# A change to a kernel

A Trainium2 kernel in raw Bass. Each change is traced through the code before it is run; then its result is given, and at the end why.

## The inputs

From the reference program:

~~~python
D_MODEL = 1024
BATCH = 1
SEQ = 512
DEPTH = 2
D_FF = 2816
MLSTM_HEADS = 4
MLSTM_HEAD_DIM = 64
MLSTM_WIDTH = MLSTM_HEADS * MLSTM_HEAD_DIM
MLSTM_CHUNK = 64
SSM_HEADS = 8
SSM_HEAD_DIM = 64
SSM_WIDTH = SSM_HEADS * SSM_HEAD_DIM
SSM_STATE = 128
SSM_GROUPS = 2
SSM_CONV = 4
SSM_CONV_DIM = SSM_WIDTH + 2 * SSM_GROUPS * SSM_STATE
SSM_CHUNK = 128
DIFF_HEADS = 4
DIFF_QK_DIM = 32
DIFF_V_DIM = 64
DIFF_WIDTH = DIFF_HEADS * DIFF_V_DIM
Q_BLOCK = 128
REL_BUCKETS = 32
REL_MAX_DIST = 128
D_MIX = MLSTM_WIDTH + SSM_WIDTH + DIFF_WIDTH
IN_SPLIT_SIZES = (MLSTM_WIDTH, MLSTM_WIDTH, MLSTM_WIDTH, MLSTM_WIDTH, MLSTM_HEADS, MLSTM_HEADS,
                  SSM_WIDTH, SSM_CONV_DIM, SSM_HEADS,
                  2 * DIFF_HEADS * DIFF_QK_DIM, 2 * DIFF_HEADS * DIFF_QK_DIM, DIFF_WIDTH)
D_IN = sum(IN_SPLIT_SIZES)
NORM_EPS = 1e-6
DEPTH_2 = 1
GRID_W = 64
CTX_LEN = 256
MIX_WIDTH = D_MODEL
DN_WIDTH = MIX_WIDTH // 2
DN_HEADS = 4
DN_HEAD_DIM = DN_WIDTH // DN_HEADS
def setup_inputs(seed=0):
    out = dict(first_inputs(seed))
    for name, value in second_inputs(seed + 1).items():
        if name != "x":
            out[name + "_2"] = value
    return out
def setup_inputs(seed=0):
    import zlib
    import numpy as np
    out = dict(_drawn_inputs(seed))
    spreads = {}
    factors = {'ssm_conv_b': 5.277,
     'ctx_2': 6.973,
     'c_ctx_2': 8.0,
     'b_mod_2': 8.0,
     'norm1_2': 8.0,
     'norm2_2': 8.0,
     'a_log_2': 3.73,
     'dn_norm_2': 8.0,
     'pool_scale_2': 4.297,
     'norm_f_2': 2.827}
    for name, (base, spread) in spreads.items():
        noise = np.random.default_rng([zlib.crc32(name.encode()), seed]).standard_normal(out[name].shape)
        drawn = base * np.exp(spread * noise) if base else spread * noise
        out[name] = __import__('jax').numpy.asarray(drawn.astype(out[name].dtype))
    for name, factor in factors.items():
        out[name] = (out[name] * factor).astype(out[name].dtype)
    return out
~~~

## The kernel

This version passes the check below. Parts that the changes do not touch are left out, as marked.

~~~python
import math
import numpy as np
import concourse.bass as bass
import concourse.mybir as mybir
from concourse.alu_op_type import AluOpType as ALU
F32 = mybir.dt.float32
FR = mybir.dt.float32r
U32 = mybir.dt.uint32
ACT = mybir.ActivationFunctionType
AX = mybir.AxisListType.X
T = 512
D = 1024
FF = 2816
# ... lines 14 to 19 left out
SLOT = 2048
CONSTS = ["ident", "one", "b32", "GT", "LE", "LT", "GE", "NEGU", "I2"]
def const_arrays():
    p = np.arange(128)[:, None]
    j = np.arange(128)[None, :]
    c = {
        "ident": p == j, "one": np.ones((128, 128)), "b32": (p // 32 == j // 32) / 32.0,
        "GT": p > j, "LE": p <= j, "LT": p < j, "GE": p >= j,
        "NEGU": np.where(p <= j, 0.0, BIG), "I2": p % 64 == j % 64,
    }
    k = np.concatenate([np.asarray(c[n], np.float32) for n in CONSTS], 1)
    sel = np.zeros((4, 4, 128), np.float32)
    for h in range(4):
        sel[h, h] = 1.0
    rel = 511 - np.arange(640)
    n = np.maximum(rel, 0)
    nf = np.maximum(n, 1).astype(np.float32)
    large = 16 + (np.log(nf / np.float32(16)) / np.float32(np.log(8.0)) * np.float32(16)).astype(np.int32)
# ... lines 38 to 44 stand in the diff
            return np.clip(q - w // 2, 0, m), np.clip(q - w // 2 + w, 0, m)
        lr, hr = bounds(8)
        lc, hc = bounds(64)
# ... lines 48 to 57 stand in the diff
ROWS = [(f"{n}{l}", w) for l in range(2) for n, w in
        (("gb_", 64), ("al_", 32), ("D_", 8), ("lam_", 128))] + [
    ("al2", 8), ("dtb2", 8), ("dn", 128)]
def offsets(spec):
    out, at = {}, 0
# ... lines 63 to 66 left out
class Count:
    def __init__(self, nc, name, k):
        self.sem, self.n, self.value, self.k = nc.alloc_semaphore(name), 0, {}, k
    def tick(self, key, by=1):
        self.n += by
        assert self.value.setdefault(key, self.n) == self.n, key
        return self.sem, by
    def at(self, key):
        return self.sem, (self.value.get(key, 1) if self.k.counting else self.value[key])
class Part:
    def __init__(self, count, name):
        self.count, self.name = count, name
    def tick(self, key, by=1):
        return self.count.tick((self.name, key), by)
    def at(self, key):
        return self.count.at((self.name, key))
# ... lines 83 to 85 left out
    def wait_ge(self, *points):
        for sem, v in points:
            if self.seen.get(sem.name, 0) < v:
                self.seen[sem.name] = v
                self.h.wait_ge(sem, v)
# ... lines 91 to 93 left out
class Ring:
    def __init__(self, k, name, slots, before=None):
        self.slots, self.count, self.released = slots, 0, {}
        self.landed = [k.count(f"{name}{i}") for i in range(len(slots))]
        self.before = before or {}
# ... lines 99 to 105 left out
    def free(self, e, n):
        i = self.place(n)
        if n >= len(self.slots):
            for c, key in self.released.get(self.last(n), ()):
                e.wait_ge(c.at(key))
        else:
            for c, key in self.before.get(i, ()):
                e.wait_ge(c.at(key))
    def load(self, e, n, src, w=SLOT):
# ... lines 115 to 117 left out
    def at(self, n):
        return self.landed[self.place(n)].at(n)
    def slot(self, n, w=SLOT):
        return self.slots[self.place(n)][:, 0:w]
class Once(Ring):
# ... lines 123 to 131 left out
    def load(self, e, n, src):
        i, c = self.place(n), 0
        self.free(e, n)
        for part in self.slots[i]:
            w = part.shape[1]
            e.h.dma_start(part, src[:, c:c + w]).then_inc(*self.landed[i].tick(n if c + w == SLOT else (n, c), 16))
            c += w
    def chunk(self, n, c):
        for part in self.slots[self.place(n)]:
# ... lines 141 to 143 left out
def mm(e, out, l, r, start=True, stop=True):
    return e.h.matmul(out, l, r, start=start, stop=stop)
# ... lines 146 to 149 left out
def tt(e, out, a, b, op):
    return e.h.tensor_tensor(out, a, b, op)
def ts(e, out, a, s1, op0, s2=None, op1=None):
    if op1 is None:
        return e.h.tensor_scalar(out, a, s1, None, op0)
    return e.h.tensor_scalar(out, a, s1, s2, op0, op1)
def stt(e, out, a, s, b, op0, op1):
    return e.h.scalar_tensor_tensor(out, a, s, b, op0, op1)
# ... lines 158 to 161 left out
def v3(ap, a):
    return ap.rearrange("p (a b) -> p a b", a=a)
def v4(ap, a, b):
    return ap.rearrange("p (a b c) -> p a b c", a=a, b=b)
# ... lines 166 to 175 left out
class Kernel:
    def __init__(self, nc, A, out_x):
        self.nc, self.A, self.out_x, self.counting = nc, A, out_x, True
# ... lines 179 to 181 left out
        self.bank = [nc.alloc_psum_tensor(f"ps{i}", [128, 512], F32) for i in range(8)]
        al = self.al
        self.ring = Ring(self, "w_landed", [al(SLOT) for _ in range(NSLOT)])
        self.kst = al(128 * len(CONSTS))
        self.K = {n: self.kst[:, i * 128:(i + 1) * 128] for i, n in enumerate(CONSTS)}
        self.CO = {n: i * 128 for i, n in enumerate(CONSTS)}
        self.sel = al(512)
# ... lines 189 to 202 left out
        self.b4f = al(2048)
# ... lines 204 to 216 left out
    def count(self, name):
        if name not in self.counts:
            self.counts[name] = Count(self.nc, name, self)
        return self.counts[name]
    def at(self, a, n, dt=F32):
        h = self.nc.alloc_sbuf_tensor_at(f"b{self.nbuf}", [128, n], dt, offset=MEM_AT + 4 * a)
        self.nbuf += 1
        self.where[h.name] = a
        return h[:, :]
# ... lines 226 to 232 left out
    def reset(self, to=None):
        self.top = self.base if to is None else to
    def fr(self, ap):
        return self.at(self.where[ap.tensor.name] + ap.offset, ap.shape[1], FR)
# ... lines 237 to 239 left out
    def col(self, n, i=0, w=1):
        return self.cols[:, self.coff[n][0] + i:self.coff[n][0] + i + w]
# ... lines 242 to 248 left out
class Stage:
    def __init__(self, k, kind, name):
        self.k, self.name = k, name
        self.P, self.S, self.V, self.G = (Part(k.count(f"{kind}_{n}"), name) for n in ("sums", "acts", "vecs", "pools"))
# ... lines 253 to 256 left out
    def enter(self, e):
        for c, key in self.before.ends:
            e.wait_ge(c.at(key))
    def sp(self, e):
        pass
    def pool(self, e):
        pass
class Item:
    def __init__(self, kind, n, half, src, tag, nf=8):
        self.kind, self.n, self.half, self.src, self.tag, self.nf = kind, n, half, src, tag, nf
class Dense(Stage):
    after, presplit = None, False
    def units(self):
        fr, region = self.k.fr, self.k.units
        self.uhi = [fr(region[:, 2048 * i:2048 * i + 1024]) for i in range(3)]
        self.ulo = [fr(region[:, 2048 * i + 1024:2048 * i + 2048]) for i in range(3)]
    def add(self, kind, src, w, tag, nf=8):
        n = self.k.ring.reserve(1)
        for half in range(2):
# ... lines 276 to 286 left out
    def first(self):
# ... lines 288 to 291 left out
        it = self.items[i]
        if it.half == 0:
            self.k.ring.load(e, it.n, *it.src)
    def views(self, i):
        it, u = self.items[i], (self.g0 + i) % 3
        slot = self.k.ring.slot(it.n, it.src[1])
# ... lines 298 to 306 left out
        it = self.items[i]
        return self.P.at(("sum", i + 1 if it.kind == "tok" and it.half == 0 else i))
    def split_act(self, e, i):
        hi, lo, src = self.views(i)
        e.wait_ge(self.k.ring.at(self.items[i].n))
# ... lines 312 to 317 left out
    def split_lo(self, e, i):
        hi, lo, src = self.views(i)
        e.wait_ge(self.S.at(("hi", i)))
        tt(e, lo, src, hi.bitcast(F32), ALU.subtract).then_inc(*self.lower(i).tick(("lo", i)))
# ... lines 322 to 329 left out
    def fm_pe(self, e, i, bank, n, src, ready, order=range(8)):
        hi, lo, _ = self.views(i)
# ... lines 332 to 337 left out
    def tok_pe(self, e, i, bank, src, ready, tiles=(0, 1)):
        half = self.items[i].half
        w = [self.views(j) for j in (i - half, i - half + 1)]
        for t in [2 * half + j for j in tiles]:
            c = slice(t * 128, t * 128 + 128)
            for k in range(8):
                hi, lo, _ = w[k // 4]
# ... lines 345 to 379 left out
    def norm_dve(self, e, bank, n):
        r = self.k.ms[:, 0:n // 128]
        e.wait_ge(self.P.at("norm"))
        ts(e, r, bank[:, 0:n // 128], 1.0 / D, ALU.mult, EPS, ALU.add).then_inc(*self.V.tick("mean"))
# ... lines 384 to 391 left out
    def scale_act(self, e, bank, n, dst, full=None):
# ... lines 393 to 400 left out
    def scale_dve(self, e, n, src, dst, scale_col, shift_col=None, full=None, behind=()):
        r = self.rstd[:, 0:n]
        e.wait_ge(self.S.at("rstd"))
        for k in range(9):
# ... lines 405 to 414 left out
            if k:
                j = k - 1
                e.wait_ge(self.S.at(("nhi", j)))
                tt(e, dst(j)[1], self.norm_tmp(j, n, full), dst(j)[0].bitcast(F32), ALU.subtract).then_inc(
# ... lines 419 to 447 left out
class Begin(Dense):
    def __init__(self, k):
        super().__init__(k, "begin", "start")
        self.items = []
        self.dma = {n: k.count(f"in_{n}") for n in ("cols", "k_const")}
# ... lines 453 to 458 left out
    def act(self, e):
        k, A, after = self.k, self.k.A, self.after
        e.h.dma_start(k.cols, A["cols"]).then_inc(*self.dma["cols"].tick(0, 16))
# ... lines 462 to 476 left out
        k, after = self.k, self.after
# ... lines 478 to 487 left out
class Modulation(Stage):
# ... lines 489 to 491 left out
        self.oh, self.rb, self.neg = al(640), al(4), al(640)
# ... lines 493 to 495 left out
        self.dma = {n: k.count(f"in_{n}") for n in ("k_oh", "rel_bias", "k_neg", "smallw", "k_sel", "rows", "F_out", "bias", "crow")}
# ... lines 497 to 509 left out
    def sp(self, e, name, i):
        k, A = self.k, self.k.A
# ... lines 512 to 524 left out
        k, B = self.k, self.k.bank
# ... lines 526 to 537 left out
    def act(self, e, name, i):
        k, A = self.k, self.k.A
# ... lines 540 to 589 left out
    def pool(self, e, name, i):
        k = self.k
        if name == "relout":
            e.wait_ge(self.V.at(("F", 1, 3)))
            e.h.dma_start(k.Fd.ap().rearrange("h p x -> p h x"), self.F).then_inc(*self.dma["F_out"].tick(0, 16))
            e.wait_ge(self.dma["F_out"].at(0))
            src = bass.AP(tensor=k.Fd, offset=127, ap=[[639, 128], [128 * 640, 4], [1, 512]])
            e.h.dma_start(k.bias4, src).then_inc(*self.dma["bias"].tick(0, 16))
        elif name == "MOD":
            self.consts(e)
# ... lines 600 to 664 left out
class Delta(Stage):
    SETUP = ("soft", "beta", "decay", "cum", "first")
    NAMES = ("ex", "kk", "tr", "lev0", "lev1", "lev2", "lev3", "lev4", "lev5", "Y", "off", "wu", "wS", "state")
    def __init__(self, k, name, nt, kT, Kt, Vt, qT, ab, O, groups, parts, al, host=None):
        super().__init__(k, "delta", name)
        self.ready, self.after = host is None, None
# ... lines 671 to 675 left out
        part = lambda a: [a[:, 128 * q:128 * q + 128] for q in range(m)]
# ... lines 677 to 685 left out
        self.B = k.bank[8 - m:]
# ... lines 687 to 718 left out
    def pool(self, e, *step):
        return self.pool_step(e, *step) if step else self.run(e, self.pool_step, self.after and self.after.early_pool)
# ... lines 721 to 725 left out
    def tile(self, step, j):
        return step if j < 4 else self.nt - 1 - step
# ... lines 728 to 731 left out
    def cs(self, step, j):
        return slice(self.tile(step, j) * 128, self.tile(step, j) * 128 + 128)
    def half(self, j):
        return (0, 64) if j < 4 else (64, 0)
    def pe_step(self, e, name, r):
        k, P, S, V, G, K = self.k, self.P, self.S, self.V, self.G, self.k.K
        nt, n8 = self.nt, 8 * self.nt
        s, J = self.rounds[r]
        R = (slice(0, 64), slice(64, 128))
# ... lines 741 to 841 left out
    def pair_pe(self, e, lev, s, pair):
        P, S, V = self.P, self.S, self.V
        R = (slice(0, 64), slice(64, 128))
        (L, M), (B, C) = ([x[j % self.m] for j in pair] for x in (self.LB, self.B))
# ... lines 846 to 862 left out
        k, P, S, V = self.k, self.P, self.S, self.V
# ... lines 864 to 922 left out
    def weights(self, e, r, j, part):
        K, s = self.k.K, self.rounds[r][0]
# ... lines 925 to 928 left out
    def dve_step(self, e, name, r):
        k, P, S, V, G, K = self.k, self.P, self.S, self.V, self.G, self.k.K
# ... lines 931 to 966 left out
        for j in J if name not in self.SETUP else ():
# ... lines 968 to 983 left out
            elif name[:3] == "lev" and (q % 2 or name != "lev0"):
                lev, T = int(name[3]), self.LB[q][:, 128:192]
# ... lines 986 to 998 left out
                    e.h.tensor_copy(self.TT[q][0:64, 0:64], B[0:64, 128:192]).then_inc(*V.tick((s, j, "T", 6)))
# ... lines 1000 to 1026 left out
        k, S, G = self.k, self.S, self.G
# ... lines 1028 to 1054 left out
class Context(Conv):
# ... lines 1056 to 1070 left out
        self.dma = k.count("in_ctx")
# ... lines 1072 to 1091 left out
        src, dst = (self.kT, self.Kt) if m < 2 else (self.vT, self.Vt)
# ... lines 1093 to 1095 left out
    def pool(self, e, name, i):
        pass
    def pe(self, e, name, i):
        k, P, S, V, B = self.k, self.P, self.S, self.V, self.k.bank
# ... lines 1100 to 1118 left out
        elif name == "turn":
            e.wait_ge(S.at(("raw", 7)), V.at(("cmean", 0)), V.at(("cfin", 3)))
            src, _ = self.turn(i)
# ... lines 1122 to 1126 left out
        k, P, S, V, B = self.k, self.P, self.S, self.V, self.k.bank
# ... lines 1128 to 1146 left out
        k, P, S, V, B = self.k, self.P, self.S, self.V, self.k.bank
# ... lines 1148 to 1175 left out
class FFN(Dense):
# ... lines 1177 to 1185 left out
        self.items, self.nt = [], 4
# ... lines 1187 to 1227 left out
    def pool(self, e):
        for name, i in self.steps():
            if name == "guest":
                self.guest.pool(e, *i)
            elif name == "nsplit":
                self.after.split_pool(e, i)
        yield
# ... lines 1235 to 1268 left out
    def pe(self, e):
        k, P, S, V = self.k, self.P, self.S, self.V
        for name, i in self.steps():
# ... lines 1272 to 1277 left out
            elif name == "sum":
# ... lines 1279 to 1290 left out
                else:
                    grp = it.tag[1]
                    hi, lo, _ = self.views(i)
# ... lines 1294 to 1301 left out
        k, P, S, V = self.k, self.P, self.S, self.V
# ... lines 1303 to 1336 left out
        k, P, S, V = self.k, self.P, self.S, self.V
# ... lines 1338 to 1380 left out
class Mixer(Dense):
# ... lines 1382 to 1384 left out
    def __init__(self, k, l):
# ... lines 1386 to 1400 left out
        cut = lambda at, n: r[:, at:at + n]
# ... lines 1402 to 1421 left out
        self.items = []
        win = k.A["win"][l]
        for kind, name, first, n in (("fm", "xbc", 2, 4), ("fm", "qk", 0, 2), ("tok", "V1", 8, 1), ("fm", "dqk", 6, 2),
                                     ("tok", "dv", 12, 1), ("tok", "z", 10, 2), ("tok", "mo", 9, 1)):
            for i in range(n):
                self.add(kind, win[first + i], SLOT, (name, i))
        self.np = len(self.items)
        for blk in range(4):
# ... lines 1430 to 1433 left out
    def out_pe(self, e, j, places):
# ... lines 1435 to 1437 left out
        hi, lo, _ = self.views(i)
# ... lines 1439 to 1456 left out
    def raw_pe(self, e, i, blocks):
        hi, lo, _ = self.views(i)
# ... lines 1459 to 1486 left out
    THIRDS = ((0, 4, 10, 16), (0, 5, 11, 16))
# ... lines 1488 to 1595 left out
    def put(self, i):
        kind, blk, half = self.items[i].tag
# ... lines 1598 to 1624 left out
    def pe(self, e):
        k, P, S, V, G, K, B = self.k, self.P, self.S, self.V, self.G, self.k.K, self.k.bank
# ... lines 1627 to 1793 left out
    def third_pe(self, e, i, m):
        half = self.items[i].half
# ... lines 1796 to 1798 left out
        cut = self.THIRDS[half]
        for n in range(cut[m], cut[m + 1]):
            t, c = n // 8, n % 8
            j = i - half + c // 4
            hi, lo, _ = self.views(j)
# ... lines 1804 to 1810 left out
        k, P, S, V, B = self.k, self.P, self.S, self.V, self.k.bank
# ... lines 1812 to 1844 left out
        P, S, V, B = self.P, self.S, self.V, self.k.bank
# ... lines 1846 to 1863 left out
        P, S, V, B = self.P, self.S, self.V, self.k.bank
# ... lines 1865 to 1884 left out
    def act(self, e):
        k, P, S, V, G, B = self.k, self.P, self.S, self.V, self.G, self.k.bank
        self.enter(e)
        for name, i in self.steps():
# ... lines 1889 to 2037 left out
            elif name == "parts":
                e.wait_ge(P.at(("turn", {0: 1, 6: 7}.get(i, i))))
                act(e, self.op(i)[0], B[self.turn_bank(i)][:, :], ACT.Copy, scale=k.col(f"yw_{self.l}", i)).then_inc(
                    *S.tick(("yhi", i)))
            yield
    def tap_act(self, e, n):
# ... lines 2044 to 2048 left out
        act(e, self.cvt[n % 4], self.xbc[:, n, 0:512], ACT.Identity, k.col(f"cb_{self.l}", n), k.cols[:, w:w + 1]).then_inc(
# ... lines 2050 to 2059 left out
    def dve(self, e):
        k, P, S, V, K, B, G = self.k, self.P, self.S, self.V, self.k.K, self.k.bank, self.G
        self.enter(e)
        for name, i in self.steps():
# ... lines 2064 to 2108 left out
            elif name == "mA":
                h = i
                e.wait_ge(P.at(("pv", h - 2)) if h >= 2 else P.at(("ssd", 7)), V.at(("Es", 7, 3)))
                for s in range(4):
# ... lines 2113 to 2118 left out
                    tt(e, self.dg[x], B[7][:, s0:s0 + 128], K["NEGU"], ALU.add).then_inc(*V.tick(("dg", h, s)))
# ... lines 2120 to 2132 left out
            elif name == "dsum":
                e.wait_ge(P.at(("dsum", i)))
                ts(e, self.dcol[:, 16 * i:16 * i + 16], B[6 if i < 3 else 7][:, 0:16], EPS, ALU.add).then_inc(*V.tick(("dmean", i)))
# ... lines 2136 to 2150 left out
            elif name == "sA":
# ... lines 2152 to 2160 left out
                tt(e, v3(self.dg2[x], 4), v3(B[2 + x][:, :], 4), K["NEGU"].unsqueeze(1).to_broadcast([128, 4, 128]),
                   ALU.subtract).then_inc(*V.tick(("dg2", h)))
# ... lines 2163 to 2174 left out
            elif name == "sroot":
                ms = self.sms
                e.wait_ge(S.at(("ssq", 1, 3)))
                ts(e, ms, ms, 1.0 / 256, ALU.mult, EPS, ALU.add).then_inc(*V.tick("smean"))
                e.wait_ge(V.at("smean"))
                e.h.reciprocal(ms, ms).then_inc(*V.tick("srec"))
            elif name == "snorm":
                g = i
                e.wait_ge(S.at("srs"))
                for t in range(4):
                    y, c = self.Yg(t, g), 4 * g + t
                    ts(e, y, y, self.sms[:, c:c + 1], ALU.mult).then_inc(*V.tick(("snorm", t, g)))
            elif name == "parts":
                e.wait_ge(P.at(("turn", i)), S.at(("yhi", i)))
                stt(e, self.op(i)[1], B[self.turn_bank(i)][:, :], k.col(f"yw_{self.l}", i), self.op(i)[0].bitcast(F32), ALU.mult,
                    ALU.subtract).then_inc(*V.tick(("ylo", i)))
            yield
    def rms_dve(self, e, i, Y, ms, which, there):
        V, S, l = self.V, self.S, self.l
# ... lines 2194 to 2198 left out
        if i == 4:
# ... lines 2200 to 2202 left out
            ts(e, ms, ms, 1.0 / 64, ALU.mult, EPS, ALU.add).then_inc(*V.tick((which, "mean")))
# ... lines 2204 to 2215 left out
    def pool(self, e):
        k, V, G, S = self.k, self.V, self.G, self.S
        self.enter(e)
        for name, i in self.steps():
# ... lines 2220 to 2223 left out
            elif name == "gates":
# ... lines 2225 to 2230 left out
                ts(e, self.u1, self.e1, 1.0, ALU.add).then_inc(*G.tick("gu"))
                e.wait_ge(G.at("gu"))
                ts(e, self.d1, self.u1, -1.0, ALU.add).then_inc(*G.tick("gd"))
                e.wait_ge(G.at("gd"))
                tt(e, self.e1, self.e1, self.d1, ALU.subtract).then_inc(*G.tick("ge"))
                ts(e, self.SPx, self.SPx, 0.0, ALU.max).then_inc(*G.tick("relu"))
# ... lines 2237 to 2246 left out
                ts(e, self.X[:, :, 4:12], self.X[:, :, 4:12], -1.0, ALU.mult).then_inc(*G.tick("X"))
            elif name == "cum":
                e.wait_ge(S.at("Bg"))
                tt(e, self.cc, self.G1[:, :, 0:4], self.Bg, ALU.subtract).then_inc(*G.tick("cc"))
# ... lines 2251 to 2272 left out
        k, S, V = self.k, self.S, self.V
# ... lines 2274 to 2281 left out
        S, V = self.S, self.V
# ... lines 2283 to 2285 left out
    def gate_dve(self, e, name):
        k, P, S, V, B = self.k, self.P, self.S, self.V, self.k.bank
# ... lines 2288 to 2293 left out
        elif name == "mt":
# ... lines 2295 to 2302 left out
            tt(e, lam[:, 4:5], lam[:, 2:3], lam[:, 3:4], ALU.subtract).then_inc(*V.tick("lamdiff"))
            e.wait_ge(V.at("lamdiff"))
            ts(e, lam[:, 5:6], lam[:, 4:5], self.lam_init, ALU.add).then_inc(*V.tick("lam"))
class Mixer2(Conv):
    def __init__(self, k):
# ... lines 2308 to 2313 left out
        self.gate, self.ab = v3(al(2048), 4), v3(al(64), 4)
        vTf, tmpf = al(2048), al(2048)
        self.vT = self.O = v3(vTf, 4)
        self.poolT = v3(tmpf, 4)
# ... lines 2318 to 2330 stand in the diff
                          (8, "ut"), (9, "ut")):
            self.add("fm" if kind == "fm" else "tok", w[blk], SLOT, (kind, blk))
# ... lines 2333 to 2338 stand in the diff
            self.load_sp(e, i)
        for g in range(4):
            self.k.ring.load(e, self.nbox + g, self.k.A["k_box"][g])
        yield
    def steps(self):
        yield from self.first()
        yield "norm", 0
        pend, fin = [], []
        for i, it in enumerate(self.items):
            late = it.kind == "tok" and it.half
# ... lines 2349 to 2371 left out
            if it.tag[0] == "fm":
# ... lines 2373 to 2375 left out
                if self.scale(c) is not None:
# ... lines 2377 to 2385 left out
        for g in range(4):
            yield "box", g
# ... lines 2388 to 2390 left out
    def conv_of(self, i):
        it = self.items[i]
        return 2 * it.tag[1] + it.half
    def tok_to(self, i):
# ... lines 2395 to 2400 stand in the diff
        return [src[:, i, t * 128:t * 128 + 128] for i in range(4)], dst[:, t, :]
    def pe(self, e):
        k, P, S, V, B = self.k, self.P, self.S, self.V, self.k.bank
        self.enter(e)
        for name, i in self.steps():
# ... lines 2406 to 2409 left out
            elif name == "sum" and i > 1:
# ... lines 2411 to 2416 left out
                else:
                    old = [j for j in range(i) if self.items[j].kind == "tok" and self.items[j].half == it.half]
                    if old:
                        e.wait_ge(S.at(("tok", old[-1])))
# ... lines 2421 to 2436 left out
            elif name == "turn":
                if i < 4:
                    e.wait_ge(S.at(("tok", len(self.items) - 1)))
# ... lines 2440 to 2443 left out
                src, _ = self.turn(i)
                for c in range(4):
                    e.wait_ge(self.conv_done(4 + 4 * (i // 4) + c))
                    p = k.tr(e, B[i % 6][:, c * 128:c * 128 + 128], src[c])
# ... lines 2448 to 2463 stand in the diff
                e.wait_ge(S.at(("mT", i)), self.dma.at(0))
                if i >= 2:
                    e.wait_ge(V.at(("pool", i - 2)))
                mm(e, B[b][:, :], self.poolw[:, i * 128:i * 128 + 128], self.mT[:, i, :]).then_inc(*P.tick(("pool", i)))
            yield
    def pair_pe(self, e):
# ... lines 2470 to 2472 left out
        for c in range(8):
            e.wait_ge(self.V.at(("h", c)))
            for i in range(2):
                hi, lo, _ = w[i]
                p = mm3(e, self.k.bank[4 + i][:, :], (hi[:, c, :], lo[:, c, :]), self.hp(c), c == 0, c == 7)
                if c == 7:
                    p.then_inc(*self.P.tick(("sum", i)))
    def act(self, e):
# ... lines 2481 to 2486 stand in the diff
            elif name == "norm":
                self.split_act(e, 2)
                self.norm_act(e, B[7], 512)
# ... lines 2490 to 2494 left out
            elif name == "sum":
# ... lines 2496 to 2499 left out
                else:
                    e.wait_ge(P.at(("sum", i)))
                    half = 0.5 if it.tag[0] == "gate" else 1.0
                    act(e, self.tok_to(i), v3(B[it.half][:, :], 2), ACT.Copy, scale=half).then_inc(*S.tick(("tok", i)))
# ... lines 2504 to 2507 left out
            elif name == "gate":
                e.wait_ge(S.at(("tok", self.last_gate - 1 + i // 2)), P.at("small_tr"))
# ... lines 2510 to 2515 left out
            elif name == "box":
                e.wait_ge(P.at(("box", i)), V.at(("conv", 11, 3)))
                e.h.copy(self.mT[:, i, :], B[2 * (i % 2)][:, :]).then_inc(*S.tick(("mT", i)))
            yield
    def dve(self, e):
        k, P, S, V, B = self.k, self.P, self.S, self.V, self.k.bank
# ... lines 2522 to 2524 left out
        for name, i in self.steps():
            if name == "split":
                self.split_dve(e, i)
            elif name == "norm":
# ... lines 2529 to 2531 left out
                for c in range(9):
# ... lines 2533 to 2537 left out
                    if c:
                        hi, lo = self.hp(c - 1)
                        e.wait_ge(S.at(("nhi", c - 1)))
                        stt(e, lo, k.two[(c - 1) % 2], k.MOD[:, c - 1, 0:1], hi.bitcast(F32), ALU.add, ALU.subtract).then_inc(
# ... lines 2542 to 2561 left out
                e.wait_ge(P.at(("turn", i)))
                e.h.tensor_copy(self.turn(i)[1], B[i % 6][:, :]).then_inc(*V.tick(("turn", i)))
            elif name == "O":
                e.wait_ge(P.at(("turn", 7)))
# ... lines 2566 to 2573 stand in the diff
        super().__init__(k, "outb", "outb")
        self.m, self.nt, self.delta = m, 4, delta
        self.ms = k.oms
        at = k.where[m.O.tensor.name]
# ... lines 2578 to 2581 left out
        self.dma = k.count("in_router")
        tail = k.at(k.where[k.sw.tensor.name], 1024)
        cut = lambda a: [k.fr(a[:, 512 * i:512 * i + 512]) for i in range(a.shape[1] // 512)]
        self.ohi = cut(k.hTf[:, 1024:3072]) + cut(m.qkf[:, 2048:4096])
        self.olo = cut(m.qkf[:, 0:2048]) + cut(k.hTf[:, 0:1024]) + cut(tail)
        self.units()
        self.items = []
        for blk in range(4):
            self.add("fm", k.A["wout2"][0, blk], SLOT, ("out", blk))
# ... lines 2591 to 2622 left out
    def mean_dve(self, e, t):
# ... lines 2624 to 2626 left out
        ts(e, ms, ms, 1.0 / 128, ALU.mult, EPS, ALU.add).then_inc(*self.V.tick(("mean", t)))
# ... lines 2628 to 2639 left out
    def early_act(self, e, name, i):
# ... lines 2641 to 2646 left out
        elif name == "pool":
            e.wait_ge(self.delta.P.at((3, self.delta.rounds[3][1][-1], "kk")))
            e.h.copy(self.op(4 + i)[0], self.m.poolT[:, i, :]).then_inc(*self.S.tick(("yhi", 4 + i)))
# ... lines 2650 to 2654 left out
    def early_pool(self, e, name, i):
# ... lines 2656 to 2662 left out
        elif name == "pool":
            e.wait_ge(self.V.at(("normed", 11)), self.S.at(("yhi", 4 + i)))
            tt(e, self.op(4 + i)[1], self.m.poolT[:, i, :], self.op(4 + i)[0].bitcast(F32), ALU.subtract).then_inc(
                *self.G.tick(("ylo", 4 + i)))
    def part_pe(self, e, i, order, start, stop):
        hi, lo, _ = self.views(i)
# ... lines 2669 to 2676 left out
    def pe(self, e):
        k, P, S, V, B = self.k, self.P, self.S, self.V, self.k.bank
# ... lines 2679 to 2688 left out
        for i in range(8):
# ... lines 2690 to 2692 left out
            if i == 1:
                e.wait_ge(V.at("wsum"))
                mm(e, B[7][:, 0:16], k.K["one"], self.wsum).then_inc(*P.tick("base"))
# ... lines 2696 to 2704 left out
    def act(self, e):
        k, P, S, V, B = self.k, self.P, self.S, self.V, self.k.bank
# ... lines 2707 to 2711 left out
        e.h.dma_start(self.wr, v3(k.A["smallw"][:, 384:512], 8)).then_inc(*self.dma.tick(0, 16))
# ... lines 2713 to 2724 left out
    def dve(self, e):
        k, P, S, V, B = self.k, self.P, self.S, self.V, self.k.bank
# ... lines 2727 to 2730 left out
        for c in range(4):
            e.wait_ge(S.at(("yhi", c)))
            tt(e, self.op(c)[1], B[c][:, :], self.op(c)[0].bitcast(F32), ALU.subtract).then_inc(*V.tick(("ylo", c)))
        for i in range(8):
# ... lines 2735 to 2740 left out
            if i == 0:
                e.wait_ge(self.dma.at(0))
# ... lines 2743 to 2751 left out
class Experts(Dense):
# ... lines 2753 to 2755 left out
        at = k.where[k.units.tensor.name]
# ... lines 2757 to 2778 left out
        self.oh = [k.fr(x) for x in k.two]
        self.xt = [self.xe, later_a[:, 0:1024], later_b[:, 0:1024], later_b[:, 1024:2048]]
        self.rows = [later_a[:, 1024:1536], later_a[:, 1536:2048], k.two[0], self.iot]
        half = lambda a: [a[:, 0:SLOT], a[:, SLOT:2 * SLOT]]
# ... lines 2783 to 2789 left out
        self.dma = {n: k.count(f"d_{n}") for n in ("h",)}
        self.gat = [k.count(f"gather{i}") for i in range(8)]
        self.ring = Once(k, "e_landed", self.slots, (8, 15, 16))
# ... lines 2793 to 2799 left out
        self.ring.before[7] = [(self.before.G, ("gate", 3))]
        self.ring.before[8] = [(self.before.V, ("normed", 15))]
# ... lines 2802 to 2804 left out
        self.ring.before[13] = self.ring.before[14] = self.ring.before[15] = [(self.before.P, ("sum", 7))]
        self.ring.before[16] = [(self.P, ("ht", 7))]
        self.ring.before[17] = self.ring.before[18] = self.ring.before[19] = [(self.gat[0], 0)]
# ... lines 2808 to 2823 left out
    def wide_pe(self, e, pr, m, bank, src, halves=(0, 1)):
        for kh in halves:
            n = 24 * pr + 4 * m + 2 * kh
            e.wait_ge(self.ring.at(n), self.ring.at(n + 1))
# ... lines 2828 to 2845 left out
    def y_pe(self, e, pr):
        P, V = self.P, self.V
        for c in range(8):
            e.wait_ge(V.at(("ye", pr, 1)), V.at(("oh", pr)))
# ... lines 2850 to 2855 left out
            mm(e, b[:, :], self.ylo[:, f], self.oh[pr % 2], False, True).then_inc(*P.tick(("y", pr, c)))
# ... lines 2857 to 2875 left out
        S, V = self.S, self.V
# ... lines 2877 to 2889 left out
        k, P, S, V, B = self.k, self.P, self.S, self.V, self.k.bank
# ... lines 2891 to 2902 left out
        for src, rev, b, name in ((self.vals, self.rev[:, 64:128], 0, "vT"), (self.idxf, self.rev[:, 0:64], 2, "ixT")):
# ... lines 2904 to 2957 left out
    def act(self, e):
        k, P, S, V, B = self.k, self.P, self.S, self.V, self.k.bank
# ... lines 2960 to 2970 left out
        for pr in range(8):
            x = pr % 2
            for h in range(2):
# ... lines 2974 to 2977 left out
                if pr == 7 and h == 0:
                    e.wait_ge(V.at(("oh", 7)))
# ... lines 2980 to 3022 left out
    def final_mean(self, e, g):
        V = self.V
# ... lines 3025 to 3028 left out
        ts(e, m, m, 1.0 / D, ALU.mult, EPS, ALU.add).then_inc(*V.tick(("mean", g)))
        e.wait_ge(V.at(("mean", g)))
        e.h.reciprocal(m, m).then_inc(*V.tick(("recip", g)))
    def final_dve(self, e):
        P, S, V, B = self.P, self.S, self.V, self.k.bank
        for h in range(2):
# ... lines 3035 to 3042 left out
            tt(e, self.ylo[:, cs], t, self.yhi[:, cs].bitcast(F32), ALU.subtract).then_inc(*V.tick(("ylo", h)))
# ... lines 3044 to 3060 left out
    def xT_dve(self, e, pr):
        P, V = self.P, self.V
        if pr >= 2:
            e.wait_ge(P.at(("y", pr - 2, 7)))
        ts(e, self.oh[pr % 2], self.iot, self.ixf[:, pr:pr + 1], ALU.is_equal).then_inc(*V.tick(("oh", pr)))
# ... lines 3066 to 3076 left out
    def dve(self, e):
        k, P, S, V, B, lg, mx = self.k, self.P, self.S, self.V, self.k.bank, self.lg, self.mx
# ... lines 3079 to 3081 left out
        ts(e, r, B[7][:, 0:4], 1.0 / D, ALU.mult, EPS, ALU.add).then_inc(*V.tick("mean"))
# ... lines 3083 to 3092 left out
        tt(e, lg, lg, bc, ALU.subtract).then_inc(*V.tick("shifted"))
# ... lines 3094 to 3115 left out
        ts(e, self.rev[0:32, 0:64], self.idxf[0:32, 63::-1], self.later[0:32, :], ALU.add).then_inc(*V.tick("idxf"))
# ... lines 3117 to 3124 left out
        tt(e, self.ixf, B[2][:, 0:8], self.far[:, 8:16], ALU.subtract).then_inc(*V.tick("apart"))
# ... lines 3126 to 3131 left out
        ts(e, self.vT, self.best, 0.5, ALU.mult).then_inc(*V.tick("vT"))
        e.wait_ge(V.at("ixf"), self.G.at("iota"))
        self.xT_dve(e, 0)
        for pr in range(8):
# ... lines 3136 to 3138 left out
            for h in range(2):
                e.wait_ge(S.at(("tanh", pr, h)))
                t = self.ex[h]
                stt(e, t, t, 1.0, B[2 * h][:, :], ALU.add, ALU.mult).then_inc(*V.tick(("silu", pr, h)))
                e.wait_ge(V.at(("silu", pr, h)), P.at(("w", pr, 2 * h + 1, 1)))
# ... lines 3144 to 3151 left out
            for h in range(2):
                cs = slice(h * 512, h * 512 + 512)
                e.wait_ge(S.at(("ye", pr, h)), V.at("vT"))
                stt(e, self.ylo[:, cs], B[4 + h][:, :], self.vT[:, pr:pr + 1], self.yhi[:, cs].bitcast(F32), ALU.mult,
                    ALU.subtract).then_inc(*V.tick(("ye", pr, h)))
        yield
    def pool(self, e):
        k, P, V, G = self.k, self.P, self.V, self.G
        self.enter(e)
        e.h.iota(self.iot, [[1, 512]], base=0, channel_multiplier=0, allow_small_or_imprecise_dtypes=True).then_inc(
            *G.tick("iota"))
        e.h.iota(self.later[0:32, :], [[1, 1]], base=0, channel_multiplier=1, allow_small_or_imprecise_dtypes=True).then_inc(
            *G.tick("row"))
        e.wait_ge(G.at("row"))
        ts(e, self.later[0:32, :], self.later[0:32, :], 16.0, ALU.is_ge, 256.0, ALU.mult).then_inc(*G.tick("later"))
        e.wait_ge(self.dma["h"].at(3), V.at("ixT"))
        for pr in range(8):
            if pr:
                e.wait_ge(P.at(("xT", pr - 1, 1)))
            e.h.indirect_dma_start(self.xe, None, k.hd.ap(),
                                   bass.IndirectOffsetOnAxis(ap=self.ixT[:, pr:pr + 1], axis=0)).then_inc(
                *self.gat[pr].tick(0, 16))
        yield
def build(nc, A, out_x):
    k = Kernel(nc, A, out_x)
    first = FFN(k, 0, "n1_0", Modulation)
# ... lines 3178 to 3193 left out
    d.after = MixerOut(k, m, d)
# ... lines 3195 to 3197 left out
        b.before = a
# ... lines 3199 to 3238 left out
def lay_out(i):
# ... lines 3240 to 3249 left out
    for j, (n, l) in enumerate(pairs):
        cut = [0, 768, 1536, 2304, FF] if j == 0 else [0, 512, 1280, 2048, FF]
# ... lines 3252 to 3263 left out
    o["crow"] = np.tile(np.concatenate([f(i["c_2"])[0].reshape(-1), f(i["c_ctx_2"]).reshape(-1)])[None], (128, 1))
    for n, k in (("eg", "w_gate_2"), ("eu", "w_up_2"), ("ed", "w_down_2")):
        w = f(i[k])[0]
        o[n] = w.reshape(16, 2, 4, 128, 2, 512).transpose(0, 4, 1, 3, 2, 5).reshape(64, 128, 2048)
    k8 = lambda a: a.reshape(8, 128, -1).transpose(1, 0, 2).reshape(128, -1)
    sm = [np.concatenate([w_[:, 1024:1032], w_[:, 2568:2576]], 1) for w_ in f(i["w_in"])]
    o["smallw"] = np.concatenate([k8(sm[0]), k8(sm[1]), k8(w2[:, 1536:1552]), k8(f(i["w_router_2"])[0])], 1)
    o["poolw"] = f(i["pool_w_2"])[0].transpose(1, 0, 2).reshape(128, 512)
    c8 = lambda a: a.reshape(-1, 128).T
    cols, rows = {}, {}
    for l in range(2):
# ... lines 3275 to 3277 left out
        cols[f"cw_{l}"] = f(i["ssm_conv_w"])[l].reshape(4, 8, 128).transpose(2, 1, 0).reshape(128, 32)
        cols[f"cb_{l}"] = c8(f(i["ssm_conv_b"])[l])
        cols[f"qw_{l}"] = np.tile(f(i["diff_q_norm_w"])[l].reshape(64), 2)[:, None]
        cols[f"kw_{l}"] = np.tile(f(i["diff_k_norm_w"])[l].reshape(64), 2)[:, None]
        gb = np.concatenate([f(i["mlstm_gate_bias"])[l].reshape(8), f(i["ssm_dt_bias"])[l]])
# ... lines 3283 to 3287 left out
        rows[f"lam_{l}"] = f(i["diff_lambda"])[l].reshape(128)
# ... lines 3289 to 3291 left out
    cols["cw2"] = f(i["conv_w_2"])[0].reshape(4, 12, 128).transpose(2, 1, 0).reshape(128, 48)
    cols["psc"] = c8(f(i["pool_scale_2"])[0])
    cols["bmod"] = c8(f(i["b_mod_2"])[0])
    rows["al2"] = f(i["a_log_2"])[0].reshape(8)
    rows["dtb2"] = f(i["dt_bias_2"])[0].reshape(8)
    rows["dn"] = f(i["dn_norm_2"])[0]
    o["cols"] = np.concatenate([cols[n] for n, _ in COLS], 1)
    o["rows"] = np.tile(np.concatenate([rows[n] for n, _ in ROWS])[None], (128, 1))
# ... lines 3300 to 3306 stand in the diff
    from concourse.bass_utils import run_bass_kernel_spmd as _run
    nc = _bacc.Bacc("TRN2", target_bir_lowering=False, num_devices=1)
    arrays = {"in_" + n: a for n, a in lay_out(inputs).items()}
    A = {n[3:]: nc.dram_tensor(n, a.shape, mybir.dt.from_np(a.dtype), kind="ExternalInput").ap()
         for n, a in arrays.items()}
    out = nc.dram_tensor("out_x", (T, D), F32, kind="ExternalOutput").ap()
    build(nc, A, out)
    r = _run(nc, [arrays], core_ids=[0])
    return r.results[0]["out_x"].reshape(1, T, D)
~~~

## The check

Each version is built for the chip and then run in the instruction-level simulator with its race detector on. The run must end, and the outputs must be finite and agree with the reference within bounds. A version can fail by a data race, a semaphore race, a deadlock, NaN or inf, wrong values, a read of memory that it has not written, or a refusal by the build. The simulator fills memory that was never written with NaN and refuses most reads of bytes that still belong to an earlier tile.

## Change 1, to the kernel above

~~~diff
--- before.py
+++ after.py
@@ -38,7 +38,7 @@
     bucket = np.where(n < 16, n, np.minimum(large, 31))
     oh = ((bucket[None, :] == np.arange(32)[:, None]) & (rel >= 0)[None, :]).astype(np.float32)
     neg = np.tile(np.where(rel < 0, np.float32(-BIG), np.float32(0.0)), (128, 1))
-    box = np.zeros((4, 512, 512), np.float32)
+    box, inv = np.zeros((4, 512, 512), np.float32), np.zeros((4, 512))
     for g, w in enumerate((2, 4, 8, 16)):
         def bounds(m):
             q = np.arange(m)
@@ -48,10 +48,10 @@
         R = ((np.arange(8)[None] >= lr[:, None]) & (np.arange(8)[None] < hr[:, None])) * 1.0
         C = ((np.arange(64)[None] >= lc[:, None]) & (np.arange(64)[None] < hc[:, None])) * 1.0
         cnt = ((hr - lr)[:, None] * (hc - lc)[None, :]).astype(np.float64).reshape(512)
-        K = np.kron(R, C) / cnt[:, None] - np.eye(512)
-        box[g] = K.T
+        box[g] = (np.kron(R, C) - np.diag(cnt)).T
+        inv[g] = 1.0 / cnt
     box = box.reshape(4, 4, 128, 512).transpose(0, 2, 1, 3).reshape(4, 128, 2048)
-    return k, sel.reshape(4, 512), oh, neg.astype(np.float32), np.ascontiguousarray(box)
+    return k, sel.reshape(4, 512), oh, neg.astype(np.float32), np.ascontiguousarray(box), np.tile(inv.reshape(1, 2048), (128, 1)).astype(np.float32)
 COLS = [(f"{n}{l}", w) for l in range(2) for n, w in
         (("n1_", 8), ("nm_", 8), ("n2_", 8), ("cw_", 32), ("cb_", 8), ("qw_", 1), ("kw_", 1), ("yw_", 8))] + [
     ("norm1", 8), ("norm2", 8), ("cw2", 48), ("psc", 4), ("bmod", 48), ("normf", 8)]
@@ -2318,13 +2318,16 @@
         self.utf, self.rawf = al(2048), al(2064)
         self.ut, self.mT, raw = v3(self.utf, 4), v3(self.rawf[:, 0:2048], 4), v3(self.rawf, 4)
         self.poolw = al(512)
+        self.uhi4 = k.fr(tmpf).rearrange("p (g t c) -> p t g c", g=4, t=4)
+        self.ulo4 = k.fr(self.utf).rearrange("p (t g c) -> p t g c", g=4, t=4)
+        self.inv = v3(k.b4f, 4)
         self.Kt, self.Vt = v3(k.low[:, 0:2048], 4), v3(k.low[:, 2048:4096], 4)
         self.units()
         self.hp = k.parts(k.hTf, k.low)
         self.conv_init(raw, 512, [tmpf[:, 512 * i:512 * i + 512] for i in range(4)], 0,
                        lambda i: (self.qT, self.kT, self.vT)[i // 4][:, i % 4, :],
                        lambda i: (128.0 ** -0.5, 1.0, None)[i // 4])
-        self.dma = k.count("in_poolw")
+        self.dma, self.dma_inv = k.count("in_poolw"), k.count("in_inv")
         self.items = []
         w = k.A["win2"]
         for blk, kind in ((0, "fm"), (1, "fm"), (6, "gate"), (2, "fm"), (3, "fm"), (7, "gate"), (4, "fm"), (5, "fm"),
@@ -2333,6 +2336,7 @@
         self.number()
         self.last_gate = max(i for i, it in enumerate(self.items) if it.tag[0] == "gate")
         self.nbox = k.ring.reserve(4)
+        self.bx = [v3(k.fr(k.ring.slot(self.nbox + g)), 4) for g in range(4)]
         self.ends = [(self.V, "O"), (self.S, ("mT", 3)), (self.P, ("pool", 3))]
     def sp(self, e):
         for i in range(len(self.items)):
@@ -2395,6 +2399,20 @@
         kind, blk, half = self.items[i].tag
         h = blk % 2
         return (self.gate if kind == "gate" else self.ut)[:, 2 * half:2 * half + 2, h * 256:h * 256 + 256]
+    def cut(self, i):
+        _, blk, half = self.items[i].tag
+        return slice(2 * half, 2 * half + 2), slice(2 * (blk % 2), 2 * (blk % 2) + 2)
+    def reach(self, g, t):
+        w = 2 << g
+        return slice(64 * max(0, 2 * t - w // 2 + 1), 64 * min(8, 2 * t + 2 + w // 2))
+    def box_pe(self, e, g, bank, bx):
+        wide = sorted(range(4), key=lambda t: self.reach(g, t).start - self.reach(g, t).stop)
+        for part in (self.uhi4, self.ulo4):
+            for t in wide:
+                first = part is self.uhi4 and t == wide[0]
+                c = slice(0, 512) if first else self.reach(g, t)
+                p = mm(e, bank[:, c], part[:, t, g, :], bx[:, t, c], first, part is self.ulo4 and t == wide[3])
+        return p
     def turn(self, m):
         t = m % 4
         src, dst = (self.kT, self.Kt) if m < 4 else (self.vT, self.Vt)
@@ -2448,16 +2466,13 @@
                 p.then_inc(*P.tick(("turn", i)))
             elif name == "box":
                 n = self.nbox + i
-                bx = v3(k.ring.slot(n), 4)
                 a = 2 * (i % 2)
-                e.wait_ge(k.ring.at(n))
+                e.wait_ge(self.G.at(("bx", i)), self.G.at(("ulo", len(self.items) - (3 if i < 2 else 1))))
                 if i >= 2:
                     e.wait_ge(S.at(("mT", i - 2)))
                 else:
                     e.wait_ge(S.at(("turn", 7)), V.at(("turn", 6)))
-                for t in range(4):
-                    p = mm(e, B[a][:, :], self.ut[:, t, i * 128:i * 128 + 128], bx[:, t, :], t == 0, t == 3)
-                p.then_inc(*P.tick(("box", i)))
+                self.box_pe(e, i, B[a], self.bx[i]).then_inc(*P.tick(("box", i)))
                 k.ring.released[n] = [(P, ("box", i))] + (self.delta.ends if i >= 2 else [])
             elif name == "pool":
                 b = 2 * (i % 2) + 1
@@ -2481,6 +2496,7 @@
         k, P, S, V, B = self.k, self.P, self.S, self.V, self.k.bank
         self.enter(e)
         e.h.dma_start(self.poolw, k.A["poolw"]).then_inc(*self.dma.tick(0, 16))
+        e.h.dma_start(k.b4f, k.A["k_inv"]).then_inc(*self.dma_inv.tick(0, 16))
         for name, i in self.steps():
             if name == "split":
                 self.split_act(e, i)
@@ -2566,8 +2582,23 @@
                 e.h.memset(self.O.rearrange("p a b -> p (a b)"), 0.0).then_inc(*V.tick("O"))
                 self.delta.dve_step(e, "first", 0)
             elif name == "pool":
-                e.wait_ge(P.at(("pool", i)))
-                ts(e, self.poolT[:, i, :], B[2 * (i % 2) + 1][:, :], k.col("psc", i), ALU.mult).then_inc(*V.tick(("pool", i)))
+                e.wait_ge(P.at(("pool", i)), self.dma_inv.at(0))
+                stt(e, self.poolT[:, i, :], B[2 * (i % 2) + 1][:, :], k.col("psc", i), self.inv[:, i, :], ALU.mult,
+                    ALU.mult).then_inc(*V.tick(("pool", i)))
+            yield
+    def pool(self, e):
+        k, S, V, G, n = self.k, self.S, self.V, self.G, len(self.items)
+        for name, i in (("bx", 0), ("bx", 1), ("ut", n - 4), ("ut", n - 3), ("bx", 2), ("ut", n - 2), ("ut", n - 1), ("bx", 3)):
+            if name == "bx":
+                e.wait_ge(k.ring.at(self.nbox + i))
+                e.h.tensor_copy(self.bx[i], v3(k.ring.slot(self.nbox + i), 4)).then_inc(*G.tick(("bx", i)))
+            else:
+                t, g = self.cut(i)
+                src = v4(self.utf, 4, 4)[:, t, g, :]
+                e.wait_ge(S.at(("tok", i)), V.at(("silu", 11)))
+                e.h.tensor_copy(self.uhi4[:, t, g, :], src).then_inc(*G.tick(("uhi", i)))
+                e.wait_ge(G.at(("uhi", i)))
+                tt(e, self.ulo4[:, t, g, :], src, self.uhi4[:, t, g, :].bitcast(F32), ALU.subtract).then_inc(*G.tick(("ulo", i)))
             yield
 class MixerOut(Dense):
     def __init__(self, k, m, delta):
@@ -3300,7 +3331,7 @@
     o["rel_bias"] = f(i["rel_bias"])
     o["xt"] = k8(f(i["x"])[0].T)
     o["ctxt"] = k8(f(i["ctx_2"])[0].T)
-    o["k_const"], o["k_sel"], o["k_oh"], o["k_neg"], o["k_box"] = const_arrays()
+    o["k_const"], o["k_sel"], o["k_oh"], o["k_neg"], o["k_box"], o["k_inv"] = const_arrays()
     return {n: np.ascontiguousarray(a) for n, a in o.items()}
 def kernel(**inputs):
     import concourse.bacc as _bacc
~~~

### Trace

1. The hunks in order.
- `const_arrays`: `box[g]` becomes `(kron(R, C) - diag(cnt)).T`, small integers; new `inv[g] = 1/cnt`, tiled to [128, 2048].
- `Mixer2.__init__`: `uhi4` is a float32r alias of `tmpf`, `ulo4` a float32r alias of `utf`, `inv` a view of `k.b4f`; new semaphore `in_inv`.
- `self.bx[g]`: float32r aliases of ring slots `nbox + g`.
- `cut`, `reach`, `box_pe`: eight matmuls per group into bank `B[a]`, a = 0, 2, 0, 2.
- PE "box": the ring wait is replaced by `G ("bx", i)` and `G ("ulo", ...)`.
- ACT: a DMA of `k_inv` into `k.b4f`.
- DVE "pool": `stt` with `inv`, waiting on `dma_inv`.
- New `pool` stream on GpSimd: in-place "bx" copies, "ut" splits.
- `lay_out`: `k_inv`.

2. The algebra. Old: `K = kron/cnt[q] - eye`, so K = (kron - diag(cnt))/cnt[q], with q the output token. After the transpose q is the column of `bx`, so of `mT[:, g, :]` and of the pool matmul's output. `poolw` contracts over partitions only, so a per-column factor commutes with it. `inv[:, i, :]` is `v3(b4f, 4)`, columns 512i to 512i+512, which is `inv[i]`. The product `(B * psc) * inv` equals the old one. Entries are 0, 1 or 1 - cnt, with cnt at most 8 × 16 = 128, integers of 7 bits. The Trainium skill does not give float32r's mantissa width.

3. `reach`: does it cover every output row that source tile t (grid rows 2t, 2t+1) feeds? Output row q takes sources in [q - w/2, q + w/2). So q > s - w/2 and q ≤ s + w/2, giving q from 2t - w/2 + 1 to 2t + 1 + w/2. That is the slice as written.
- g=0: t=0 0:192, t=1 128:320, t=2 256:448, t=3 384:512.
- g=1: t=0 0:256, t=1 64:384, t=2 192:512, t=3 320:512.
- g=3: all 0:512.
Outside these columns `bx[:, t, :]` is zero, the diagonal lying inside.

4. PSUM flags. The first matmul writes `slice(0, 512)` with `start=True`: bits cleared over the bank, then set on all 512 columns. The other seven have `start=False` and add on sub-ranges whose bits are set. For g=0 `wide` = [0, 1, 2, 3]; for g=1 [1, 2, 0, 3]. The Trainium skill's page "TensorE: Matmul & The Clock Gate" states that matmuls start and end in program order, so the tick on the last covers all eight. `stop` is only on the last, which for g=0 is a partial range (384:512); the flag does not alter the sums.

5. Items. Ten blocks × two halves = 20 items; 16, 17 are block 8, and 18, 19 are block 9. `cut(16)` = t 0:2, g 0:2; `cut(17)` = t 2:4, g 0:2; 18 and 19 give g 2:4. `tok_to` writes `ut[:, 2*half:.., h*256:..]`, the same region since g·128 = h·256. Box 0 and 1 wait `("ulo", 17)`, box 2 and 3 wait `("ulo", 19)`. The G count runs bx0=1, bx1=2, uhi16=3, ulo16=4, uhi17=5, ulo17=6, bx2=7, uhi18=8, ulo18=9, uhi19=10, ulo19=11, bx3=12. A count of 6 means six completions, and uhi18 comes later in the per-core FIFO, so items 16 and 17 are split by then.

6. Inside the Pool stream. The `tt` reads `uhi4` after `e.wait_ge(G.at(("uhi", i)))`, and overwrites `src` in place element for element, the copy's read being complete by the same wait. `ulo4` layout "(t g c)" matches `v4(utf, 4, 4)`. Successive items touch disjoint regions. All operands are SBUF, four-byte, with three free dims at most; GpSimd touches no PSUM. ACT's writes of items 18, 19 fall on g 2:4, disjoint from what PE reads for box 0 and 1.

7. `uhi4` over `tmpf`, which is also the conv scratch and `poolT`. Can the Pool write land on live conv data? It waits `V.at(("silu", 11))`, the last of twelve conv channels; the `Conv` lines that say whether a later step still uses the scratch are left out. Can `poolT[:, i, :]` overwrite `uhi4` too early? Layout "(g t c)" puts group g at columns 512g to 512g+512, exactly `poolT[:, g, :]`. DVE writes it after `P ("pool", i)`, which waits `S ("mT", i)`, which waits `P ("box", i)`. The reads of group i are finished and other groups are not touched.

8. Ring slots. Pool waits `k.ring.at(nbox + i)` before the copy, PE waits `("bx", i)`, and release stays `(P, ("box", i))`, which follows both. A cycle needs a box load to wait on something behind the Pool stream. Order bx0, bx1 precede "ut" 16: loads nbox and nbox+1 (ring positions 10, 11 after ten weight blocks) wait for release of blocks NSLOT earlier, released by item splits that do not wait on G. bx2 needs a weight slot if NSLOT ≥ 3, otherwise box 0, whose G ticks 1 to 6 come earlier. bx3 likewise. No cycle forms in the printed lines. NSLOT is left out. `released` adds `delta.ends` for slots 2 and 3, a sign that Delta reuses them afterwards, after the box matmuls as before.

9. The `k_inv` DMA into `k.b4f`. The bytes exist already (`self.b4f = al(2048)`), so no space grows. By its name the buffer backs `bias4`, loaded under "relout" and used by the first mixers. The DMA follows `self.enter(e)` on ACT, which waits for `before.ends`; the first mixers lie at least one stage earlier. Is `b4f` used by the stage before, by Context, or by Delta during Mixer2? Lines of these stages are left out, and beside the change's own no printed line of Mixer2, Delta or MixerOut names it. The read waits `dma_inv.at(0)` = 16 on its own semaphore, one DMA in flight. A later writer of `b4f` has to be ordered after the last "pool" `stt`, which `V ("pool", 3)` or a later V tick gives and `V "O"` does not; no such writer is printed.

10. DVE `stt`: one PSUM tensor input, one SBUF tensor input, one SBUF pointer scalar, all from partition 0. Legal.

11. Removed waits. `k.ring.at(n)` on PE is replaced transitively by `("bx", i)`. PE's order after the `ut` writes now comes through `("ulo", ...)`, which follows `S ("tok", i)`. Bank waits `("mT", i-2)` and the "turn" waits are kept. The new `pool` omits `enter`, but each write waits on a ring landing or on this stage's S and V ticks. It is a generator like `Experts.pool`; `build`'s dispatch is left out.

12. Weighing. No printed line gives a certain fault. The riskiest new access is the Pool write of `uhi4` into the conv scratch, closed by `V.at(("silu", 11))`; next is the DMA into `b4f`, closed by `self.enter(e)`. Residual risks are a race on either buffer in unprinted code, or a refusal of float32r output on GpSimd or of the narrowed matmuls. The forecast is a pass.

Verdict before the run: it passes the check (chance of passing: 66 in 100).

### Result

The version passed the check.

## Why change 1 passed

A near version read memory that it had not written, or went out of bounds:

~~~text
RuntimeError: Attempt to read data for sbuf tensor b358_24212 (id: 365) accessed memory that's potentially conflicting with
  - b0_50 (line 222, 
~~~

From that version to this one:

~~~diff
--- before.py
+++ after.py
@@ -2337,4 +2337,5 @@
         self.last_gate = max(i for i, it in enumerate(self.items) if it.tag[0] == "gate")
         self.nbox = k.ring.reserve(4)
+        self.bx = [v3(k.fr(k.ring.slot(self.nbox + g)), 4) for g in range(4)]
         self.ends = [(self.V, "O"), (self.S, ("mT", 3)), (self.P, ("pool", 3))]
     def sp(self, e):
@@ -2466,12 +2467,11 @@
             elif name == "box":
                 n = self.nbox + i
-                bx = v3(k.fr(k.ring.slot(n)), 4)
                 a = 2 * (i % 2)
-                e.wait_ge(k.ring.at(n), self.G.at(("ulo", len(self.items) - (3 if i < 2 else 1))))
+                e.wait_ge(self.G.at(("bx", i)), self.G.at(("ulo", len(self.items) - (3 if i < 2 else 1))))
                 if i >= 2:
                     e.wait_ge(S.at(("mT", i - 2)))
                 else:
                     e.wait_ge(S.at(("turn", 7)), V.at(("turn", 6)))
-                self.box_pe(e, i, B[a], bx).then_inc(*P.tick(("box", i)))
+                self.box_pe(e, i, B[a], self.bx[i]).then_inc(*P.tick(("box", i)))
                 k.ring.released[n] = [(P, ("box", i))] + (self.delta.ends if i >= 2 else [])
             elif name == "pool":
@@ -2588,7 +2588,10 @@
             yield
     def pool(self, e):
-        S, V, G = self.S, self.V, self.G
-        for i, it in enumerate(self.items):
-            if it.tag[0] == "ut":
+        k, S, V, G, n = self.k, self.S, self.V, self.G, len(self.items)
+        for name, i in (("bx", 0), ("bx", 1), ("ut", n - 4), ("ut", n - 3), ("bx", 2), ("ut", n - 2), ("ut", n - 1), ("bx", 3)):
+            if name == "bx":
+                e.wait_ge(k.ring.at(self.nbox + i))
+                e.h.tensor_copy(self.bx[i], v3(k.ring.slot(self.nbox + i), 4)).then_inc(*G.tick(("bx", i)))
+            else:
                 t, g = self.cut(i)
                 src = v4(self.utf, 4, 4)[:, t, g, :]
~~~

The box matmuls now read the ring slot through a float32r alias. `fr` calls `at`, which runs `alloc_sbuf_tensor_at(f"b{self.nbuf}", ...)`: a new tensor over the same bytes. The ring's DMA writes the slot under its first name, from `al(SLOT)`.

The deciding rule is the simulator's, as the check and the message state it: most reads of bytes that still belong to an earlier tile are refused, as the read here was.

The near version built `bx = v3(k.fr(k.ring.slot(n)), 4)` and let PE read it after `k.ring.at(n)` with no write under that name. The message refuses a read of `b358_24212` as conflicting with `b0_50`. These are likely that alias and the ring's first slot, since the ring's `al(SLOT)` is the first `al` call printed in `Kernel`.

The passing version builds `self.bx` once and has GpSimd run `tensor_copy(self.bx[i], v3(k.ring.slot(self.nbox + i), 4))` after the ring landing. PE waits `self.G.at(("bx", i))`, so the alias is written under its own name, with the landing ordered before it. `uhi4` and `ulo4` are likewise written by GpSimd before PE reads them.

In the near version the bytes had landed and the read was ordered, so harm on a chip is not shown (not run).

The trace in hindsight. Step 8 held the deciding lines, the Pool copy after `k.ring.at(nbox + i)` and PE's wait on `("bx", i)`, but treated them as ordering alone. It never asked who writes the alias `self.bx` under its own name, which is what the near version lacked. Step 12 therefore ranked `uhi4` and `b4f` as riskiest and left this access out. Steps 7, 8, 9 and 11 rested on left-out lines (`Conv`, NSLOT, users of `b4f`, `build`); step 9 guessed `bias4` from a name. The pass settles, for the build and simulator, the races on both buffers, the ring cycle, float32r output on GpSimd and the narrowed matmuls.

To carry over. When a change reads a buffer through a new alias tensor made by `k.fr`, find the instruction that writes those bytes under the alias's name and the wait that puts it before the first read; a wait on the DMA that filled the original name does not satisfy the simulator.
